# A change to a kernel

A Trainium2 kernel in Tile. Each change is traced through the code before it is run; then its result is given, and at the end why.

## The inputs

From the reference program:

~~~python
D_MODEL = 1024
BATCH = 1
SEQ = 512
DEPTH = 2
POOL_WIDTH = D_MODEL // 4
FOURIER_WIDTH = D_MODEL // 4
ATTN_WIDTH = D_MODEL // 2
POOL_WINDOWS = (2, 4, 8, 16)
N_POOL_GROUPS = len(POOL_WINDOWS)
POOL_GROUP_DIM = POOL_WIDTH // N_POOL_GROUPS
N_FOURIER_GROUPS = 4
FOURIER_GROUP_DIM = FOURIER_WIDTH // N_FOURIER_GROUPS
ATTN_HEADS = 4
ATTN_HEAD_DIM = ATTN_WIDTH // (2 * ATTN_HEADS)
ATTN_V_DIM = 2 * ATTN_HEAD_DIM
Q_BLOCK = 128
D_FF = 2816
IN_COLS = POOL_WIDTH + FOURIER_WIDTH + 3 * ATTN_WIDTH
NORM_EPS = 1e-6
N_MIXERS = 2
N_NSA_LAYERS = (DEPTH + 1) // 2
N_HGRN_LAYERS = DEPTH // 2
NSA_HEADS = 16
NSA_KV_GROUPS = 4
NSA_GROUP_SIZE = NSA_HEADS // NSA_KV_GROUPS
NSA_HEAD_DIM = D_MODEL // NSA_HEADS
NSA_Q_DIM = NSA_HEADS * NSA_HEAD_DIM
NSA_KV_DIM = NSA_KV_GROUPS * NSA_HEAD_DIM
NSA_IN_DIM = NSA_Q_DIM + 6 * NSA_KV_DIM + 3 * NSA_HEADS
CMP_BLOCK = 32
CMP_STRIDE = 16
SEL_BLOCK = 64
N_SELECT = 8
WINDOW = 512
Q_BLOCK_2 = 32
FORCED_SCORE = 1.0e4
def setup_inputs(seed=0):
    out = dict(first_inputs(seed))
    for name, value in second_inputs(seed + 1).items():
        if name != "x":
            out[name + "_2"] = value
    return out
def setup_inputs(seed=0):
    import zlib
    import numpy as np
    out = dict(_drawn_inputs(seed))
    spreads = {}
    factors = {'ada_b_2': 3.345,
     'norm_g_2': 4.691,
     'nsa_q_gain_2': 8.0,
     'nsa_k_gain_2': 8.0,
     'nsa_cmp_pe_2': 8.0,
     'hgrn_lower_bounds_2': 8.0,
     'hgrn_out_gain_2': 8.0}
    for name, (base, spread) in spreads.items():
        noise = np.random.default_rng([zlib.crc32(name.encode()), seed]).standard_normal(out[name].shape)
        drawn = base * np.exp(spread * noise) if base else spread * noise
        out[name] = jnp.asarray(drawn.astype(out[name].dtype))
    for name, factor in factors.items():
        out[name] = (out[name] * factor).astype(out[name].dtype)
    return out
~~~

## The kernel

This version passes the check below. Parts that the changes do not touch are left out, as marked.

~~~python
import math
from contextlib import ExitStack
import numpy as np
import concourse.bass as bass
import concourse.tile as tile
from concourse import mybir
from concourse.masks import make_identity
F32 = mybir.dt.float32
F32R = mybir.dt.float32r
I32 = mybir.dt.int32
AF = mybir.ActivationFunctionType
OP = mybir.AluOpType
AX = mybir.AxisListType
PSUM = bass.MemoryType.PSUM
P = 128
T = 512
D = 1024
KD = D // P
FF = 2816
EPS = 1e-6
DEPTH = 2
NB2 = 24
MRAW = 7
def constants():
# ... lines 25 to 30 left out
    for g in range(2):
        s = slice(64 * g, 64 * g + 64)
        ccs[0, s, s] = np.cos(ang64) * norm
        ccs[1, s, s] = -np.sin(ang64) * norm
    inv = np.zeros((2, P, T))
    for g, w in enumerate((2, 4, 8, 16)):
        left = w // 2
        right = w - 1 - left
        cnt = np.minimum(n + right + 1, T) - np.maximum(n - left, 0)
        inv[g // 2, 64 * (g % 2):64 * (g % 2) + 64] = (1.0 / cnt)[None]
    y = np.arange(7 * P)
    dist = -np.abs(np.arange(P)[:, None] - (y[None, :] - 3 * P))
    z = np.arange(5 * P)
    d = z - (P - 1)
# ... lines 45 to 59 left out
    out = {
        "k_tri": t[:, None] < t[None],
        "k_e128": np.tile(P * np.arange(32), (P, 1)),
        "k_tok": np.concatenate([tok, tok + T], 1) - 2047,
        "k_iota": np.tile(n, (P, 1)),
        "k_lvl": np.tile(np.stack(sm, 1), (4, 1, 1)),
# ... lines 66 to 68 left out
        "k_dft64": ccs,
        "k_inv": inv,
        "k_dist": dist,
    }
    return {k: np.ascontiguousarray(v, dtype=np.float32) for k, v in out.items()}
class Net:
    def __init__(self, tc, ctx, a):
        self.tc, self.nc, self.a = tc, tc.nc, a
        self.ctx = ctx
        self.sb = ctx.enter_context(tc.tile_pool(name="sb", bufs=1))
        self.ps = ctx.enter_context(tc.tile_pool(name="ps", bufs=1, space=PSUM))
        self.dram = ctx.enter_context(tc.tile_pool(name="dram", bufs=1, space=bass.MemoryType.DRAM))
        self.n = 0
        self.raw = {}
        self.routers, self.mods, self.yd, self.ahead = {}, {}, [], False
    def t(self, tag, shape=(P, T), dt=F32, bufs=1, pool=None):
        self.n += 1
        return (pool or self.sb).tile(list(shape), dt, tag=tag, name=f"{tag}_{self.n}", bufs=bufs)
    def p(self, tag, shape=(P, T)):
        self.n += 1
        bufs = {"mm": 3, "at": 3, "tr": 1, "ms": 1}[tag]
        return self.ps.tile(list(shape), F32, tag=tag, name=f"{tag}_{self.n}", bufs=bufs)
    def setup(self):
# ... lines 92 to 111 left out
        for l in range(DEPTH):
            for name in ("ffn1_norm", "mix_norm", "ffn2_norm"):
                put((name, l), a[name][l])
            put(("pool_scale", l), a["pool_scale"][l])
            put(("attn_head_norm", l), a["attn_head_norm"][l])
        put("final_norm", a["final_norm"])
# ... lines 118 to 135 left out
        t, at, _ = self.stacks[-1]
# ... lines 137 to 145 left out
    def flush(self):
        nc = self.nc
        t = self.stacks[-1][0]
        pt = self.p("ms")
        nc.tensor.transpose(pt[:, :P], t, self.ident)
        c = self.t(f"cols{len(self.stacks)}", (P, P))
        nc.vector.tensor_copy(c, pt[:, :P])
        self.stacks[-1][2] = c
    def col(self, name, k=0, n=1):
        i, at = self.col_at[name]
        return self.stacks[i][2][:, at + k:at + k + n]
    def rawtile(self, key, ap, kt, cols):
        if key not in self.raw:
            t = self.t("raw", (P, 2048), bufs=3)
            v = t[:, :kt * cols].rearrange("p (k n) -> p k n", k=kt)
            self.nc.sync.dma_start(v, ap.rearrange("(k p) n -> p k n", p=P))
            self.raw[key] = v
        return self.raw[key]
    def split(self, src, kt, cols):
        nc = self.nc
        hi = self.t("hi", (P, 1024), F32R, bufs=3)[:, :kt * cols].rearrange("p (k n) -> p k n", k=kt)
        lo = self.t("lo", (P, 1024), F32R, bufs=3)[:, :kt * cols].rearrange("p (k n) -> p k n", k=kt)
        nc.scalar.activation(hi, src, AF.Copy)
        nc.vector.tensor_tensor(lo, src, hi, op=OP.subtract)
        return hi, lo
    def wcols(self, name, w, c0, k0=0, kt=KD):
        u = c0 // 256 * 256
        n = min(256, w.shape[1] - u)
        r = self.rawtile((name, u, k0), w[k0 * P:(k0 + kt) * P, u:u + n], kt, n)
        m = min(P, w.shape[1] - c0)
        return self.split(r[:, :, c0 - u:c0 - u + m], kt, m)
    def mm3(self, out, lhs, rhs, first=True, last=True):
        nc = self.nc
        n = len(lhs)
        for k in range(n):
            (lh, ll), (rh, rl) = lhs[k], rhs[k]
            nc.tensor.matmul(out, lh, rh, start=first and k == 0, stop=False)
            nc.tensor.matmul(out, lh, rl, start=False, stop=False)
            nc.tensor.matmul(out, ll, rh, start=False, stop=last and k == n - 1)
    def lin_t(self, out, w, xs, first=True, last=True):
        hi, lo = w
        n = hi.shape[1]
        self.mm3(out, [(hi[:, k, :], lo[:, k, :]) for k in range(n)], xs, first, last)
    def stack(self, f, tag, bufs, pool, scale=None):
        nc = self.nc
        d = self.t("dup", (P, 544), bufs=2)[:, :T]
        for j in range(2):
            nc.sync.dma_start(d[64 * j:64 * j + 64, :], f)
        q = self.t(tag, dt=F32R, bufs=bufs, pool=pool)
        nc.scalar.activation(q, d, AF.Copy)
        nc.gpsimd.tensor_tensor(q[64:, :], d[64:, :], q[64:, :], op=OP.subtract)
        return q
# ... lines 198 to 201 left out
        at = 0
# ... lines 203 to 212 left out
    def score(self, out, q, ks, c, last=True):
        for x in range(2):
            self.nc.tensor.matmul(out, q, ks[x][:, c], start=x == 0, stop=last and x == 1)
    def rsqrt(self, out, src, tag, shape):
        nc = self.nc
        v = self.t(tag + "v", shape, bufs=2)
        h = self.t(tag + "h", shape, bufs=2)
        nc.vector.tensor_scalar(v, src, EPS, None, op0=OP.add)
        nc.vector.tensor_scalar(h.bitcast(I32), v.bitcast(I32), 1, None, op0=OP.arith_shift_right)
        nc.vector.tensor_scalar(out.bitcast(I32), h.bitcast(I32), -1, 0x5F3759DF, op0=OP.mult, op1=OP.add)
        for _ in range(3):
            nc.vector.tensor_tensor(h, out, out, op=OP.mult)
            nc.vector.scalar_tensor_tensor(h, h, -0.5, v, op0=OP.mult, op1=OP.mult)
            nc.vector.scalar_tensor_tensor(out, h, 1.5, out, op0=OP.add, op1=OP.mult)
    def rms_col(self, acc, weight):
        nc = self.nc
        pv = self.p("ms")
        for i in range(4):
            nc.tensor.matmul(pv[:, i:i + 1], acc[:, i * P:i * P + P], weight, start=True, stop=True)
        y = self.t("rcol", (P, 4), bufs=3)
        self.rsqrt(y, pv[:, :4], "rs", (P, 4))
        return y
    def rms_row(self, y, copy=True):
        nc = self.nc
        dg = self.t("tmp", bufs=6)
        for i in range(4):
            nc.vector.tensor_scalar(dg[:, i * P:i * P + P], self.ident, y[:, i:i + 1], None, op0=OP.mult)
        pb = self.p("ms")
        nc.tensor.matmul(pb, self.ones, dg, start=True, stop=True)
        if not copy:
            return pb
        rb = self.t("rb", bufs=2)
        nc.vector.tensor_copy(rb, pb)
        return rb
    def rms(self, acc, weight):
        y = self.rms_col(acc, weight)
        return self.rms_row(y), y
    def parts(self, src, scale, tag, bufs):
        nc = self.nc
        hi = self.t(tag + "h", src.shape, F32R, bufs=bufs)
        lo = self.t(tag + "l", src.shape, F32R, bufs=bufs)
        if scale is None:
            nc.scalar.activation(hi, src, AF.Copy)
            nc.vector.tensor_tensor(lo, src, hi, op=OP.subtract)
        else:
            nc.scalar.activation(hi, src, AF.Copy, scale=scale)
            nc.vector.scalar_tensor_tensor(lo, src, scale, hi, op0=OP.mult, op1=OP.subtract)
        return hi, lo
    def sumsq(self):
        return self.sumsqs((None,))[0]
    def sumsqs(self, gains):
        nc = self.nc
        accs = [None] * len(gains)
        for k in range(KD):
            for j, gain in enumerate(gains):
                s = self.t("tmp", bufs=6)
                nc.scalar.activation(s, self.xT[:, k, :], AF.Square, scale=1.0 if gain is None else self.col(gain, k))
                if accs[j] is None:
                    accs[j] = s
                else:
                    m = self.t("tmp", bufs=6)
                    nc.vector.tensor_tensor(m, accs[j], s, op=OP.add)
                    accs[j] = m
        return accs
    def enter(self, gain):
        xs = [self.parts(self.xT[:, k, :], self.col(gain, k), "x", 8) for k in range(KD)]
        rb, rc = self.rms(self.sumsq(), self.omean)
        return xs, rb, rc
    def load_x(self, x):
        nc = self.nc
        self.xT = self.t("xT", (P, KD, T))
        for i in range(4):
            r = self.t("raw", (P, 2048), bufs=3)[:, :D]
            nc.sync.dma_start(r, x[i * P:i * P + P, :])
            for h in range(2):
                pt = self.p("mm")
                for k in range(4):
                    c = (4 * h + k) * P
                    nc.tensor.transpose(pt[:, k * P:k * P + P], r[:, c:c + P], self.ident)
                nc.vector.tensor_copy(self.xT[:, 4 * h:4 * h + 4, i * P:i * P + P],
                                      pt.rearrange("p (k t) -> p k t", k=4))
    def store_x(self, out):
        nc = self.nc
        for i in range(4):
            r = self.t("raw", (P, 2048), bufs=3)[:, :D]
            for h in range(2):
                pt = self.p("mm")
                for k in range(4):
                    nc.tensor.transpose(pt[:, k * P:k * P + P], self.xT[:, 4 * h + k, i * P:i * P + P], self.ident)
                nc.vector.tensor_copy(r[:, h * T:h * T + T], pt)
            nc.sync.dma_start(out[i * P:i * P + P, :], r)
    def ffn(self, l, name, mod=None):
        nc, a = self.nc, self.a
        wg, wu, wd = (a[f"{name}_w_{s}"][l] for s in ("gate", "up", "down"))
        with self.tc.tile_pool(name=f"{name}{l}", bufs=1) as pool:
            bg = iter(())
            if mod is not None:
                bg = self.modulation(*mod, pool)
            xs, rb, _ = self.enter((f"{name}_norm", l))
            for c0, c1 in ((0, 6), (6, 12), (12, 18), (18, 22)):
                acts = []
                for f in range(c0, c1):
                    pg = self.p("mm")
                    self.lin_t(pg, self.wcols((name, l, "g"), wg, f * P), xs)
                    pu = self.p("mm")
                    self.lin_t(pu, self.wcols((name, l, "u"), wu, f * P), xs)
                    g = self.t("g", bufs=2, pool=pool)
                    nc.vector.tensor_tensor(g, pg, rb, op=OP.mult)
                    s = self.t("s", bufs=2, pool=pool)
                    nc.scalar.activation(s, g, AF.Silu)
                    u = self.t("u", bufs=2, pool=pool)
                    nc.vector.tensor_tensor(u, pu, rb, op=OP.mult)
                    nc.vector.tensor_tensor(u, s, u, op=OP.mult)
                    hi = self.t("ah", dt=F32R, bufs=8, pool=pool)
                    lo = self.t("al", dt=F32R, bufs=8, pool=pool)
                    nc.scalar.activation(hi, u, AF.Copy)
                    nc.vector.tensor_tensor(lo, u, hi, op=OP.subtract)
                    acts.append((hi, lo))
                    next(bg, None)
                for d in range(KD):
                    next(bg, None)
                    pd = self.p("mm")
                    self.lin_t(pd, self.wcols((name, l, "d"), wd, d * P, c0, c1 - c0), acts)
                    nc.vector.scalar_tensor_tensor(self.xT[:, d, :], pd, 0.5, self.xT[:, d, :],
                                                   op0=OP.mult, op1=OP.add)
            for _ in bg:
                pass
    def lam(self, l, lam_init):
        nc, a = self.nc, self.a
        v = self.t("tmp", bufs=6)[:, :256].rearrange("p (i d) -> p i d", i=4)
        for i, s in enumerate(("lam_q1", "lam_k1", "lam_q2", "lam_k2")):
            src = a[s][l]
            nc.sync.dma_start(v[:, i, :], bass.AP(src.tensor, src.offset, [[0, P], [1, 64]]))
        e = self.t("lame", (P, 2), bufs=1)
        j = self.t("tmp", bufs=6)[:, :64]
        for i in range(2):
            nc.vector.tensor_tensor_reduce(j, v[:, 2 * i, :], v[:, 2 * i + 1, :], 1.0, 0.0, OP.mult, OP.add,
                                           accum_out=e[:, i:i + 1])
        nc.scalar.activation(e, e, AF.Exp)
        n = self.t("lam", (P, 1), bufs=2)
        nc.vector.tensor_tensor(n, e[:, 1:2], e[:, 0:1], op=OP.subtract)
        nc.vector.tensor_scalar(n, n, -lam_init, None, op0=OP.add)
        return n
    def mixer(self, l):
        nc, a = self.nc, self.a
        w = a["w_in"][l]
        lam_init = 0.8 - 0.6 * math.exp(-0.3 * l)
        with self.tc.tile_pool(name=f"mix{l}", bufs=1) as pool:
            xs, rb, rc = self.enter(("mix_norm", l))
            nlam = self.lam(l, lam_init)
            dist = self.t("dist", (P, 7 * P), dt=F32R, pool=pool)
            dr = self.t("raw", (P, 2048), bufs=3)[:, :7 * P]
            nc.sync.dma_start(dr, a["k_dist"])
            nc.scalar.activation(dist, dr, AF.Copy)
            ys = [None] * 8
            v = self.t("v", (P, 4, T), pool=pool)
            heads = []
            for h in range(4):
                qk = []
                for s, c0, sc in (("q", 512, 0.125), ("k", 1024, 1.0)):
                    pt = self.p("mm")
                    self.lin_t(pt, self.wcols(("w_in", l), w, c0 + h * P), xs)
                    f = self.t("tmp", bufs=6)
                    nc.vector.scalar_tensor_tensor(f, pt, sc, rb, op0=OP.mult, op1=OP.mult)
                    for j in range(2):
                        r = slice(64 * j, 64 * j + 64)
                        if s == "q":
                            qk.append(self.stack(f[r], "qs", 4, pool))
                        else:
                            qk.append(self.double([f[r]], "kd", 4, pool))
                heads.append(qk)
                if h == 1:
                    for c in range(2):
                        self.mix_tok(("v", l, c), w, 1536 + 256 * c, xs, rc, v[:, :, 256 * c:256 * c + 256])
                if h >= 1:
                    self.diff_head(l, h - 1, heads[h - 1], dist, nlam, pool, v, ys, lam_init)
            self.diff_head(l, 3, heads[3], dist, nlam, pool, v, ys, lam_init)
            f = self.t("f", (P, 4, 256), pool=pool)
            self.mix_tok(("f", l), w, 256, xs, rc, f)
            self.fourier(l, f, pool, ys)
            self.pool_mix(l, w, xs, rb, pool, ys)
            wo = a["w_out"][l]
            for d in range(KD):
                pd = self.p("mm")
                self.lin_t(pd, self.wcols(("w_out", l), wo, d * P), ys)
                nc.vector.tensor_tensor(self.xT[:, d, :], pd, self.xT[:, d, :], op=OP.add)
    def mix_tok(self, key, w, c0, xs, rc, out, scale=1.0):
        nc = self.nc
        n = 256
        r = self.rawtile(key, w[:, c0:c0 + n], KD, n)
        wp = []
        for k in range(0, KD, 4):
            hi, lo = self.split(r[:, k:k + 4, :], 4, n)
            wp += [(hi[:, j, :], lo[:, j, :]) for j in range(4)]
        for i in range(4):
            pt = self.p("mm")
            lhs = [(h[:, i * P:i * P + P], o[:, i * P:i * P + P]) for h, o in xs]
            self.mm3(pt[:, :n], lhs, wp)
            nc.scalar.activation(out[:, i, :], pt[:, :n], AF.Copy, scale=scale if rc is None else rc[:, i:i + 1])
    def diff_head(self, l, h, qk, dist, nlam, pool, v, ys, lam_init):
        nc = self.nc
        slope = 2.0 ** (-8.0 * (h + 1) / 4)
        sid = self.t("sid", (P, P), dt=F32R, bufs=2, pool=pool)
        nc.scalar.activation(sid, self.ident, AF.Copy, scale=slope)
        at = self.t("attnT", (P, 4, T), bufs=1, pool=pool)
        for i in range(4):
            qs = slice(i * P, i * P + P)
            st = self.t("st", (P, 6), bufs=3, pool=pool)
            pr = []
            for j in range(2):
                s = self.p("at")
                self.score(s, qk[j][:, qs], qk[2 + j], slice(0, T), False)
                nc.tensor.matmul(s, sid, dist[:, (3 - i) * P:(3 - i) * P + T], start=False, stop=True)
                nc.vector.tensor_reduce(st[:, j:j + 1], s, axis=AX.X, op=OP.max, negate=True)
                e = self.t("e", bufs=4, pool=pool)
                nc.scalar.activation(e, s, AF.Exp, bias=st[:, j:j + 1], accum_out=st[:, 2 + j:3 + j])
                pr.append(e)
            nc.vector.reciprocal(st[:, 4:6], st[:, 2:4])
            nc.vector.tensor_tensor(st[:, 5:6], st[:, 5:6], nlam, op=OP.mult)
            nc.vector.tensor_scalar(pr[1], pr[1], st[:, 5:6], None, op0=OP.mult)
            nc.vector.scalar_tensor_tensor(pr[0], pr[0], st[:, 4:5], pr[1], op0=OP.mult, op1=OP.add)
            pt = self.p("tr")
            for k in range(4):
                nc.tensor.transpose(pt[:, k * P:k * P + P], pr[0][:, k * P:k * P + P], self.ident)
            nc.scalar.activation(at[:, :, qs], pt.rearrange("p (k t) -> p k t", k=4), AF.Copy)
        po = self.p("ms")
        for k in range(4):
            nc.tensor.matmul(po, v[:, k, h * P:h * P + P], at[:, k, :], start=k == 0, stop=k == 3)
        o = self.t("tmp", bufs=6)
        nc.scalar.activation(o, po, AF.Copy)
        sq = self.t("tmp", bufs=6)
        nc.scalar.activation(sq, o, AF.Square)
        rb = self.rms_row(self.rms_col(sq, self.ohead), False)
        g = self.t("hg", (P, 1), bufs=2, pool=pool)
        nc.vector.tensor_scalar(g, self.col(("attn_head_norm", l), h), 1.0 - lam_init, None, op0=OP.mult)
        nc.vector.scalar_tensor_tensor(o, o, g, rb, op0=OP.mult, op1=OP.mult)
        ys[4 + h] = self.parts(o, None, "x", 8)
    def fourier(self, l, f, pool, ys):
        nc, a = self.nc, self.a
        cs = self.t("ccs", (P, 2, P), pool=pool)
        nc.sync.dma_start(cs, a["k_dft64"].rearrange("s p n -> p s n"))
        fw = self.t("fw", (P, 2, 256), pool=pool)
        nc.sync.dma_start(fw, a["fourier_w"][l].rearrange("(k p) n -> p k n", p=P))
        tabs = []
        for s in range(2):
            r = self.t("raw", (P, 2048), bufs=3).rearrange("p (k n) -> p k n", k=4)
            nc.sync.dma_start(r, a["k_dft"][s].rearrange("(k p) n -> p k n", p=P))
            tabs.append(r)
        yt = []
        for c in range(2):
            py = self.p("ms")
            for s in range(2):
                pa = self.p("mm")
                for k in range(4):
                    nc.tensor.matmul(pa, f[:, k, c * P:c * P + P], tabs[s][:, k, :], start=k == 0, stop=k == 3)
                m = self.t("tmp", bufs=6)
                nc.scalar.activation(m, pa, AF.Copy)
                nc.tensor.matmul(py, cs[:, s, :], m, start=s == 0, stop=s == 1)
            y = self.t("tmp", bufs=6)
            nc.scalar.activation(y, py, AF.Copy)
            yt.append(y)
        for c in range(2):
            po = self.p("ms")
            for k in range(2):
                nc.tensor.matmul(po, fw[:, k, c * P:c * P + P], yt[k], start=k == 0, stop=k == 1)
            ys[2 + c] = self.parts(po, None, "x", 8)
    def pool_mix(self, l, w, xs, rb, pool, ys):
        nc, a = self.nc, self.a
        B = 8
        for c in range(2):
            bd = self.t("pw", (P, P), bufs=2, pool=pool)
            nc.vector.memset(bd, 0.0)
            for g in range(2):
                s = slice(64 * g, 64 * g + 64)
                nc.sync.dma_start(bd[s, s], a["pool_w"][l, 2 * c + g])
            inv = self.t("raw", (P, 2048), bufs=3)[:, :T]
            nc.sync.dma_start(inv, a["k_inv"][c])
            pt = self.p("mm")
            self.lin_t(pt, self.wcols(("w_in", l), w, c * P), xs)
            av = self.t("pa", (P, T + 2 * B), bufs=1, pool=pool)
            b = self.t("pb", (P, T + 2 * B), bufs=1, pool=pool)
            d = self.t("pd", (P, T + 2 * B), bufs=1, pool=pool)
            nc.vector.memset(av, 0.0)
            nc.vector.memset(b, 0.0)
            nc.vector.memset(d, 0.0)
            nc.vector.tensor_tensor(av[:, B:B + T], pt, rb, op=OP.mult)
            def add(o, i, r, dl, dr, e):
                lo, n = B - e, T + 2 * e
                nc.vector.tensor_tensor(o[r, lo:lo + n], i[r, lo + dl:lo + dl + n], i[r, lo + dr:lo + dr + n], op=OP.add)
            al, up = slice(0, P), slice(64, P)
            add(b, av, al, -1, 0, 7)
            if c == 0:
                add(d, b, up, -1, 1, 0)
                res = ((b, slice(0, 64)), (d, up))
            else:
                add(d, b, al, -1, 1, 6)
                add(b, d, al, -2, 2, 4)
                add(d, b, up, -4, 4, 0)
                res = ((b, slice(0, 64)), (d, up))
            m = self.t("tmp", bufs=6)
            for src, r in res:
                nc.vector.tensor_tensor(m[r, :], src[r, B:B + T], inv[r, :], op=OP.mult)
            nc.vector.tensor_tensor(m, m, av[:, B:B + T], op=OP.subtract)
            po = self.p("ms")
            nc.tensor.matmul(po, bd, m, start=True, stop=True)
            ys[c] = self.parts(po, self.col(("pool_scale", l), c), "x", 8)
    def final(self):
        nc = self.nc
        rb, _ = self.rms(self.sumsq(), self.omean)
        for k in range(KD):
            nc.vector.scalar_tensor_tensor(self.xT[:, k, :], self.xT[:, k, :], self.col("final_norm", k), rb,
                                           op0=OP.mult, op1=OP.mult)
    def final_enter(self, l, s):
        nc = self.nc
        m = self.mods[l, s]
        g = self.t("fgain", (P, KD))
        nc.vector.tensor_tensor(g, m[:, 24:32], self.col("final_norm", 0, KD), op=OP.mult)
        pv = self.p("ms")
        for j, acc in enumerate(self.sumsqs((None, "final_norm"))):
            for i in range(4):
                nc.tensor.matmul(pv[:, 4 * j + i:4 * j + i + 1], acc[:, i * P:i * P + P], self.omean, start=True, stop=True)
        y, z = (self.t("rcol", (P, 4), bufs=3) for _ in range(2))
        v = self.t("fms", (P, 4))
        self.rsqrt(y, pv[:, :4], "rs", (P, 4))
        nc.vector.tensor_tensor(v, pv[:, 4:8], y, op=OP.mult)
        nc.vector.tensor_tensor(v, v, y, op=OP.mult)
        self.rsqrt(z, v, "rs", (P, 4))
        nc.vector.tensor_tensor(z, z, y, op=OP.mult)
        rz = self.rms_row(z)
        ry = self.rms_row(y)
        xs = [self.modulate(k, g[:, k:k + 1], rz, m[:, k:k + 1]) for k in range(KD)]
        for k in range(KD):
            nc.vector.scalar_tensor_tensor(self.xT[:, k, :], self.xT[:, k, :], self.col("final_norm", k), ry,
                                           op0=OP.mult, op1=OP.mult)
        return xs
    def modulate(self, k, gain, rb, shift):
        nc = self.nc
        h = self.t("tmp", bufs=6)
        nc.vector.scalar_tensor_tensor(h, self.xT[:, k, :], gain, rb, op0=OP.mult, op1=OP.mult)
        hi = self.t("xh", (P, T), F32R, bufs=8)
        lo = self.t("xl", (P, T), F32R, bufs=8)
        nc.scalar.activation(hi, h, AF.Identity, bias=shift)
        nc.vector.scalar_tensor_tensor(lo, h, shift, hi, op0=OP.add, op1=OP.subtract)
        return hi, lo
    def modulation(self, l, s, pool):
        nc, a = self.nc, self.a
        if not hasattr(self, "cond"):
            self.cond = self.t("cond", (P, KD))
            nc.scalar.activation(self.cond, self.col("c", 0, KD), AF.Silu)
        w = a["ada_w_2"][l, s]
        m = self.t(f"mod{l}{s}", (P, 32))
        self.mods[l, s] = m
        for c in range(3):
            acc = self.t("macc", (P, 1024), bufs=1, pool=pool)
            for k in range(KD):
                r = self.t("araw", (P, 1024), bufs=2, pool=pool)
                nc.sync.dma_start(r, w[k * P:(k + 1) * P, c * 1024:(c + 1) * 1024])
                cd = self.cond[:, k:k + 1]
                if k == 0:
                    nc.vector.tensor_scalar(acc, r, cd, None, op0=OP.mult)
                else:
                    nc.vector.scalar_tensor_tensor(acc, r, cd, acc, op0=OP.mult, op1=OP.add)
                yield
            pm = self.p("ms")
            for k in range(KD):
                nc.tensor.matmul(pm[:, k:k + 1], acc[:, k * P:k * P + P], self.ones[:, :1], start=True, stop=True)
            i = (l * 2 + s) * 24 + 8 * c
            nc.vector.tensor_tensor(m[:, 8 * c:8 * c + 8], pm[:, :8], self.col("ada_b", i, 8), op=OP.add)
            yield
        nc.vector.scalar_tensor_tensor(m[:, 24:32], m[:, 8:16], 1.0, self.col("norm_g", (l * 2 + s) * 8, 8),
                                       op0=OP.add, op1=OP.mult)
    def enter2(self, l, s, rb=None):
        m = self.mods[l, s]
        if rb is None:
            rb, _ = self.rms(self.sumsq(), self.omean)
        return [self.modulate(k, m[:, 24 + k:25 + k], rb, m[:, k:k + 1]) for k in range(KD)]
    def add_gated(self, name, wo, ys, m, l):
        nc = self.nc
        pl = self.p("tr") if l in self.routers else None
        for d in range(KD):
            pd = self.p("mm")
            self.lin_t(pd, self.wcols((name,), wo, d * P), ys)
            if d and pl is not None:
                self.logits(pl, l, d - 1)
            nc.vector.scalar_tensor_tensor(self.xT[:, d, :], pd, m[:, 16 + d:17 + d], self.xT[:, d, :],
                                           op0=OP.mult, op1=OP.add)
        return pl
    def logits(self, pl, l, k):
        for i in range(4):
            self.nc.tensor.matmul(pl[:, 20 * i:20 * i + 20], self.xT[:, k, i * P:i * P + P], self.routers[l][0][:, k, :],
                                  start=k == 0 and i == 0, stop=k == KD - 1 and i == 3)
    def bias_line(self):
        nc, a = self.nc, self.a
        hot = self.t("raw", (P, 2048), bufs=3)[:33, :5 * P]
        nc.sync.dma_start(hot, a["k_hot"])
        rel = self.t("rel", (33, 16))
        nc.vector.memset(rel, 1.0)
        nc.sync.dma_start(rel[:32, :], a["rel_bias_2"])
        line = self.t("raw", (P, 2048), bufs=3)[:16, :5 * P]
        for c0, n in ((0, T), (T, P)):
            pt = self.p("ms")
            nc.tensor.matmul(pt[:16, :n], rel, hot[:, c0:c0 + n], start=True, stop=True)
            nc.vector.tensor_copy(line[:, c0:c0 + n], pt[:16, :n])
        self.line = self.dram.tile([16, 5 * P], F32, name="line_d")
        nc.sync.dma_start(self.line, line)
    def expand(self, y, pool):
        nc = self.nc
        rx = self.t("tmp", bufs=6).rearrange("p (i j d) -> p i j d", i=4, j=2)
        nc.vector.tensor_copy(rx, y.rearrange("p (i j) -> p i j", j=2).unsqueeze(3).to_broadcast([P, 4, 2, 64]))
        pt = self.p("tr")
        for i in range(4):
            nc.tensor.matmul(pt[:, i * P:i * P + P], rx[:, i].rearrange("p j d -> p (j d)"), self.ident,
                             start=True, stop=True)
        return pt
    def half_norm(self, fs, pool):
        nc = self.nc
        pv = self.p("ms")
        n = 8 * len(fs)
        for c, f in enumerate(fs):
            sq = self.t("tmp", bufs=6)
            nc.scalar.activation(sq, f, AF.Square)
            for i in range(4):
                nc.tensor.matmul(pv[:, 8 * c + 2 * i:8 * c + 2 * i + 2], sq[:, i * P:i * P + P], self.ohalf,
                                 start=True, stop=True)
        y = self.t("hn", (P, n), bufs=2, pool=pool)
        self.rsqrt(y, pv[:, :n], "hn", (P, n))
        return [y[:, 8 * c:8 * c + 8] for c in range(len(fs))]
    def nsa(self, xs):
        nc, a = self.nc, self.a
        m = self.mods[0, 0]
        w = a["nsa_w_in_2"][0]
        key = ("nsa_in",)
        ys = []
        with self.tc.tile_pool(name="nsa", bufs=1) as pool:
            kf = []
            for c0 in (1536, 2048):
                for c in range(2):
                    pt = self.p("mm")
                    self.lin_t(pt, self.wcols(key, w, c0 + c * P), xs)
                    f = self.t("kf", bufs=4, pool=pool)
                    nc.scalar.activation(f, pt, AF.Copy)
                    kf.append(f)
            for c, y in enumerate(self.half_norm(kf, pool)):
                rb = self.expand(y, pool)
                nc.vector.scalar_tensor_tensor(kf[c], kf[c], self.col("ks_gain" if c < 2 else "kw_gain"), rb,
                                               op0=OP.mult, op1=OP.mult)
            with self.tc.tile_pool(name="cmp", bufs=1) as cpool:
                kch, vc = self.compress(w, xs, pool, cpool)
            if (0, 1) in self.mods:
                self.router(0)
            vs = self.t("vs", (P, 4, 256), pool=pool)
            vw = self.t("vw", (P, 4, 256), pool=pool)
            self.mix_tok(("nsa", "vs"), w, 1792, xs, None, vs)
            self.mix_tok(("nsa", "vw"), w, 2304, xs, None, vw)
            pt = self.p("mm")
            self.lin_t(pt[:48, :], self.wcols(key, w, 2560), xs)
            gl = self.t("tmp", bufs=6)
            nc.scalar.activation(gl[:48, :], pt[:48, :], AF.Copy)
# ... lines 671 to 675 left out
            qg = self.t("qg", (P, 1), pool=pool)
            nc.vector.tensor_scalar(qg, self.col("q_gain"), 0.125, None, op0=OP.mult)
            qf = []
            for g in range(4):
                qs = []
                for c in range(2):
                    pt = self.p("mm")
                    self.lin_t(pt, self.wcols(key, w, (2 * g + c) * P), xs)
                    f = self.t("qf", bufs=8, pool=pool)
                    nc.scalar.activation(f, pt, AF.Copy)
# ... lines 686 to 690 left out
            with self.tc.tile_pool(name="att", bufs=1) as apool:
                self.fill(apool)
                for g in range(4):
# ... lines 694 to 696 left out
                    for t in range(2 * g, 2 * g + 2):
                        q = [self.stack(qf[t][64 * j:64 * j + 64], "qs", 4, apool) for j in range(2)]
                        self.nsa_pair(t, q, ks, kw, vs, vw, vc, gates, pool, apool, ys)
            ys = [self.parts(o, None, "x", 8) for o in ys]
        return self.add_gated("nsa_out", a["nsa_w_out_2"][0], ys, m, 0)
    def compress(self, w, xs, pool, cpool):
        nc, a = self.nc, self.a
        out = []
        for s in range(2):
            k2 = self.t("k2", (P, 4, T), bufs=1, pool=cpool)
            for c in range(2):
                pt = self.p("mm")
                self.lin_t(pt, self.wcols(("nsa_in",), w, 1024 + 256 * s + c * P), xs)
                f = self.t("tmp", bufs=6)
                nc.scalar.activation(f, pt, AF.Copy)
# ... lines 712 to 724 left out
            for i in range(16):
                nc.tensor.matmul(pp[:64, :1], w1[:, i, :], self.col("pe", 16 * s + i), start=i == 0, stop=i == 15)
            b = self.t("cb", (64, 1), bufs=2, pool=pool)
            nc.vector.tensor_copy(b, pp[:64, :1])
            act = self.t("tmp", bufs=6)[:64, :124]
            nc.scalar.activation(act, pc[:64, :124], AF.Silu, bias=b)
            if s == 0:
# ... lines 732 to 743 left out
                nc.vector.scalar_tensor_tensor(kn[:, :, :31], kc.rearrange("p (g n) -> p g n", g=4),
                                               self.col("kc_gain")[:64], y.rearrange("p (g n) -> p g n", g=4),
                                               op0=OP.mult, op1=OP.mult)
                out.append(kn)
# ... lines 748 to 754 left out
        return out
    def nsa_pair(self, t, q, ks, kw, vs, vw, vc, gates, qpool, pool, ys):
        nc = self.nc
        g = t // 2
        toep = []
        self.turn = 2 * t
        for j in range(2):
# ... lines 762 to 764 left out
            toep.append(b)
        po = self.p("tr")
        for i in range(4):
            n, ncmp = (i + 1) * P, 8 * (i + 1) - 1
# ... lines 769 to 823 left out
            for j in range(2):
                nc.tensor.matmul(po[64 * j:64 * j + 64, cs], vc[:ncmp, g, :], tc_[:ncmp, j * P:j * P + P],
                                 start=True, stop=False)
            for b0 in range(0, len(blocks), 4):
# ... lines 828 to 835 left out
                for x, (j, src, v) in enumerate(blocks[b0:b0 + 4]):
                    nc.tensor.matmul(po[64 * j:64 * j + 64, cs], v, tb[:, x * P:x * P + P], start=False,
                                     stop=b0 + x >= len(blocks) - 2)
        o = self.t("qf", bufs=8, pool=qpool)
        nc.scalar.activation(o, po, AF.Copy)
        ys.append(o)
    def hgrn_ahead(self):
        w = self.a["hgrn_w_in_2"][0]
        self.rawtile((("hgrn_in",), 1024, 0), w[:, 1024:1280], KD, 256)
        self.rawtile((("hgrn_in",), 0, 0), w[:, 0:256], KD, 256)
        self.rawtile(("hgrn", "v", 0), w[:, 2048:2304], KD, 256)
        self.ahead = self.wcols(("hgrn_in",), w, 1024), self.wcols(("hgrn_in",), w, 0)
    def hgrn(self, rb=None):
# ... lines 849 to 851 left out
        key = ("hgrn_in",)
        ys = []
        with self.tc.tile_pool(name="hgrn", bufs=1) as pool:
            xs = self.enter2(1, 0, rb)
            df = self.t("lbd", (P, 8), pool=pool)
            nc.vector.tensor_tensor(df, self.col("bounds", 8, 8), self.col("bounds", 0, 8), op=OP.subtract)
            lb = self.t("lb", (P, 8), pool=pool)
            nc.scalar.activation(lb, df, AF.Sigmoid, scale=-1.0)
            hl = self.t("hl", (P, 2, 8), pool=pool)
            for j, c in enumerate((0.5, -0.5)):
                nc.vector.tensor_scalar(hl[:, j, :], lb, 1.0 - 2.0 ** -24, c, op0=OP.min, op1=OP.mult)
            og = self.t("og", (P, 1), pool=pool)
            nc.vector.tensor_scalar(og, self.col("out_gain"), 0.5, None, op0=OP.mult)
            lvl = self.t("lvl", (P, 6, 32), pool=pool)
            nc.sync.dma_start(lvl, a["k_lvl"])
# ... lines 867 to 873 left out
            def proj(c0, first=None):
                pt = self.p("mm")
                self.lin_t(pt, first or self.wcols(key, w, c0), xs)
                th = self.t("tmp", bufs=6)
                nc.scalar.activation(th, pt, AF.Tanh, scale=0.5)
                return pt, th
            first, self.ahead = self.ahead or (None, None), False
            for p in range(4):
                ks, qs = [], []
                f = self.t("f", (P, 2, T), bufs=1, pool=pool)
                for h in (2 * p, 2 * p + 1):
                    _, th = proj(1024 + h * P, None if h else first[0])
                    k = self.t("k", bufs=4, pool=pool)
                    nc.scalar.activation(k, th, AF.Identity, scale=hl[:, 1, h:h + 1], bias=hl[:, 0, h:h + 1])
                    ks.append(k)
                    nc.scalar.activation(f[:, h % 2, :], k, AF.Copy, scale=-1.0, bias=1.0)
                lf = self.t("lf", (P, 2, T), bufs=1, pool=pool)
                nc.scalar.activation(lf, f, AF.Ln)
# ... lines 892 to 896 left out
                v = self.t("v", (P, 4, 256), bufs=2, pool=pool)
                self.mix_tok(("hgrn", "v", 2 * p), w, 2048 + 2 * p * P, xs, None, v, 0.5)
                for j in range(2):
                    h = 2 * p + j
                    cum = self.t("cum", bufs=3, pool=pool)
                    nc.vector.tensor_tensor_scan(cum, scan, lf[:, j, :], 0.0, op0=OP.mult, op1=OP.add)
                    if h == 1 and (1, 1) in self.mods:
                        self.router(1)
                    ys.append(self.hgrn_head(qs[j], ks[j], f[:, j, :], cum, v[:, :, j * P:j * P + P], ats[j], lvl, og, pool))
                for j in range(2):
                    h = 2 * p + j
                    pt, th = proj(3072 + h * P)
                    nc.vector.scalar_tensor_tensor(th, th, 1.0, pt, op0=OP.add, op1=OP.mult)
                    nc.vector.tensor_tensor(ys[h], ys[h], th, op=OP.mult)
            ys = [self.parts(y, None, "x", 8) for y in ys]
        return self.add_gated("hgrn_out", a["hgrn_w_out_2"][0], ys, m, 1)
    def hgrn_head(self, q, k, f, cum, v, at, lvl, og, pool):
        nc = self.nc
        ad = self.t("ad", (P, 4, 32), bufs=2, pool=pool)
        nc.gpsimd.memset(ad, 0.0)
        def mask(i, pg):
            nc.vector.copy_predicated(ad, lvl[:, i:i + 1, :].to_broadcast([P, 4, 32]).bitcast(I32),
                                      pg[:, :P].rearrange("p (c t) -> p c t", c=4))
        def small(pg, lhs, rhs):
            for x in range(16):
                r = slice(32 * x, 32 * x + 32)
                nc.tensor.matmul(pg[32 * (x % 4):32 * (x % 4) + 32, 32 * (x // 4):32 * (x // 4) + 32],
                                 lhs[:, r], rhs[:, r], start=True, stop=True)
# ... lines 925 to 932 left out
        for i, b in enumerate((64, 32, 16, 8, 4, 2)):
            n = T // (2 * b)
            shape = [P, n, b]
            def half(t, j):
                return t.rearrange("p (n h b) -> p n h b", h=2, b=b)[:, :, j, :]
            cm = cum.rearrange("p (n c) -> p n c", c=2 * b)[:, :, b - 1:b]
            e = self.t("lv", bufs=4, pool=pool)
            if b == 64:
                neg = self.t("neg", (P, 4), bufs=2, pool=pool)
                nc.vector.tensor_scalar(neg, cm.rearrange("p n c -> p (n c)"), -1.0, None, op0=OP.mult)
                for c in range(4):
                    nc.scalar.activation(half(e, 0)[:, c], half(cum, 0)[:, c], AF.Exp, scale=-1.0, bias=cm[:, c])
                    nc.scalar.activation(half(e, 1)[:, c], half(cum, 1)[:, c], AF.Exp, bias=neg[:, c:c + 1])
            else:
# ... lines 947 to 980 left out
        for c in range(3):
            cs = slice(c * P, c * P + P)
            nc.scalar.activation(lk[:, cs], cum[:, cs], AF.Exp, scale=-1.0, bias=cum[:, c * P + P - 1:c * P + P])
        nc.vector.tensor_tensor(lk[:, :3 * P], k[:, :3 * P], lk[:, :3 * P], op=OP.mult)
        pk = self.p("at")
# ... lines 986 to 988 left out
        nc.scalar.activation(kt, pk[:, :3 * P], AF.Copy)
        po = self.p("tr")
        st = None
        for c in range(4):
            cs = slice(c * P, c * P + P)
            nc.tensor.matmul(po[:, cs], v[:, c, :], at[:, c, :], start=True, stop=c == 0)
            if c:
                nc.tensor.matmul(po[:, cs], st, qi[:, cs], start=False, stop=True)
            if c < 3:
                pu = self.p("ms")
# ... lines 999 to 1005 left out
        o = self.t("y", bufs=8, pool=pool)
        nc.scalar.activation(o, po, AF.Copy)
        sq = self.t("tmp", bufs=6)
        nc.scalar.activation(sq, o, AF.Square)
        rb = self.rms_row(self.rms_col(sq, self.ohead), False)
        nc.vector.scalar_tensor_tensor(o, o, og, rb, op0=OP.mult, op1=OP.mult)
        return o
    def fill(self, pool):
        nc = self.nc
        self.yd = [self.dram.tile([2 * T, D], F32, name=f"yd{l}") for l in range(DEPTH)]
        z = self.t("zero", (P, D), pool=pool)
        nc.gpsimd.memset(z, 0.0)
        for y in self.yd:
            for i in range(8):
                nc.sync.dma_start(y[i * P:(i + 1) * P, :], z)
# ... lines 1021 to 1036 left out
    def first_max(self, x, m, pool, out):
        v = self.nc.vector
        e, c = (self.t(n, (P, 4, 4), bufs=2, pool=pool) for n in ("fme", "fmc"))
        v.tensor_tensor(e, x, m.unsqueeze(2).to_broadcast([P, 4, 4]), op=OP.is_equal)
        v.tensor_tensor_scan(c.rearrange("p i e -> p (i e)"), self.seg, e.rearrange("p i e -> p (i e)"), 0.0,
                             op0=OP.mult, op1=OP.add)
        v.scalar_tensor_tensor(out, c, 1.0, e, op0=OP.is_equal, op1=OP.mult)
# ... lines 1044 to 1046 left out
        def t(name, *shape):
            return self.t(name, (P,) + shape, bufs=1, pool=pool)
# ... lines 1049 to 1089 left out
        v.tensor_scalar(nb, cnt, float(P), None, op0=OP.is_gt)
# ... lines 1091 to 1097 left out
        slot, s, spk = t("slot", 4, 16), t("slots", 8), t("spk", 2, 4, 16)
        v.scalar_tensor_tensor(slot, rank3, float(P), x.unsqueeze(1).to_broadcast([P, 4, 16]), op0=OP.is_ge, op1=OP.mult)
        v.tensor_tensor(slot, slot, rank3, op=OP.add)
        v.tensor_tensor(slot, slot, e128[:, :16].unsqueeze(1).to_broadcast([P, 4, 16]), op=OP.add)
        v.tensor_tensor(spk, hots, slot.unsqueeze(1).to_broadcast([P, 2, 4, 16]), op=OP.mult)
        v.tensor_reduce(s, spk.rearrange("p k i e -> p (k i) e"), axis=AX.X, op=OP.add)
        si = self.t("si", (P, 2, 8), I32, bufs=1, pool=pool)
        pb = t("pb", 2, 8)
# ... lines 1106 to 1150 left out
        of = t("of", 8)
# ... lines 1152 to 1162 left out
    def moe(self, l, pl):
# ... lines 1164 to 1167 left out
        with self.tc.tile_pool(name=f"moe{l}", bufs=1) as pool:
# ... lines 1169 to 1185 left out
            hd = self.dram.tile([T, D], F32, name=f"hd{l}")
            yd = self.yd[l]
            for i in range(4):
                ht = self.t("ye", (P, D), bufs=2, pool=pool)
                for x in range(2):
                    pt = self.p("mm")
                    for k in range(4):
                        c = 4 * x + k
                        nc.tensor.matmul(pt[:, k * P:k * P + P], self.xT[:, c, i * P:i * P + P], dg[:, c * P:c * P + P],
                                         start=True, stop=True)
                    nc.scalar.activation(ht[:, x * T:x * T + T], pt, AF.Copy, scale=y[:, i:i + 1])
                nc.gpsimd.tensor_tensor(ht, ht, sr, op=OP.add)
                nc.sync.dma_start(hd[i * P:i * P + P, :], ht)
# ... lines 1199 to 1229 left out
    def more(self, j, oi, ti, tf, ws, iota, xe, hd, w, m, pool):
        nc = self.nc
        ci = self.t("oci", (P, 1), I32, pool=pool)
        nc.vector.tensor_copy(ci, ti[:, bass.ds(j + 16, 1)])
        cf = self.t("ocf", (P, 2), pool=pool)
        nc.vector.tensor_copy(cf[:, 0:1], tf[:, bass.ds(j + 16, 1)])
        nc.vector.tensor_copy(cf[:, 1:2], ws[:, bass.ds(j + 16, 1)])
        ec = self.t("oe", (1, 1), I32, pool=pool)
        nc.vector.tensor_copy(ec, oi[0:1, bass.ds(j, 1)])
        e = nc.values_load(ec[0:1, 0:1], engines=[mybir.EngineType.SP], min_val=0, max_val=15)
        ye = self.expert(xe, ci, cf[:, 1:2], hd, [x[bass.ds(e, 1)].rearrange("e k n -> (e k) n") for x in w], pool, True)
        self.add_rows(ye, cf[:, 0:1], iota, m)
# ... lines 1242 to 1254 left out
    def mraw(self, pool):
        x = self.turn
        self.turn += 1
        return self.t("raw", (P, 2048), bufs=3) if x % (3 + MRAW) < 3 and not self.ahead else self.t("mraw", (P, 2048), bufs=MRAW, pool=pool)
    def mpiece(self, w, k0, c0, pool):
        t = self.mraw(pool).rearrange("p (k n) -> p k n", k=4)
        self.nc.sync.dma_start(t, w[k0 * P:(k0 + 4) * P, c0:c0 + T].rearrange("(k p) n -> p k n", p=P))
        return t
    def mparts(self, w, k0, c0, pool):
        nc = self.nc
        r = self.mpiece(w, k0, c0, pool)
        out = []
        if not self.ahead:
            hi, lo = (self.t(n, (P, 1024), F32R, bufs=3).rearrange("p (k n) -> p k n", k=2) for n in ("hi", "lo"))
            nc.scalar.activation(hi, r[:, :2, :], AF.Copy)
            nc.vector.tensor_tensor(lo, r[:, :2, :], hi, op=OP.subtract)
            out = [(hi[:, z, :], lo[:, z, :]) for z in range(2)]
        return out + [self.parts(r[:, z, :], None, "x", 8) for z in range(len(out), 4)]
    def expert(self, xe, tcol, scale, hd, ws, pool, parts=False):
        nc = self.nc
        w1, w3, w2 = ws
# ... lines 1276 to 1290 left out
        for w in (w1, w3):
            po = self.p("mm")
            for k0 in (0, 4):
                wp = self.mparts(w, k0, 0, pool)
                self.mm3(po, xp[k0:k0 + 4], wp, k0 == 0, k0 == 4)
            ph.append(po)
        s = self.t("tmp", bufs=6)
        nc.scalar.activation(s, ph[0], AF.Silu)
# ... lines 1299 to 1306 left out
        ap = [(hi[:, k * P:k * P + P], lo[:, k * P:k * P + P]) for k in range(4)]
        ye = self.t("ye", (P, D), bufs=2, pool=pool) if not parts else [self.t(n, (P, 1024), F32R, bufs=3) for n in ("hi", "lo")]
        for c in range(2):
            po = self.p("mm")
            self.mm3(po, ap, self.mparts(w2, 0, c * T, pool))
            if not parts:
                nc.scalar.activation(ye[:, c * T:c * T + T], po, AF.Copy, scale=scale)
            else:
                cs = slice(c * T, c * T + T)
                nc.scalar.activation(ye[0][:, cs], po, AF.Copy, scale=scale)
                nc.vector.scalar_tensor_tensor(ye[1][:, cs], po, scale, ye[0][:, cs], op0=OP.mult, op1=OP.subtract)
        return ye
ALL = ("ffn1_0", "mix_0", "ffn2_0", "ffn1_1", "mix_1", "ffn2_1", "final", "nsa_0", "moe_0", "hgrn_1", "moe_1")
def body(ctx, tc, a, out, stages=ALL):
# ... lines 1321 to 1325 left out
    if len(ffns) < len(need):
        with tc.tile_pool(name="mod", bufs=1) as pool:
# ... lines 1328 to 1331 left out
    rb = None
    for s in stages:
# ... lines 1334 to 1349 left out
        else:
# ... lines 1351 to 1355 left out
            if not net.yd:
                with tc.tile_pool(name="zero", bufs=1) as pool:
# ... lines 1358 to 1360 left out
def kernel(**inputs):
# ... lines 1362 to 1368 left out
    for k, v in given.items():
        arrays[f"in_{k}_dram"] = v
        aps[k] = nc.dram_tensor(f"in_{k}_dram", v.shape, mybir.dt.from_np(v.dtype), kind="ExternalInput").ap()
    out = nc.dram_tensor("out_0_dram", (T, D), F32, kind="ExternalOutput").ap()
# ... lines 1373 to 1377 left out
~~~

## The check

Each version is built for the chip and then run in the instruction-level simulator with its race detector on. The run must end, and the outputs must be finite and agree with the reference within bounds. A version can fail by a data race, a semaphore race, a deadlock, NaN or inf, wrong values, a read of memory that it has not written, or a refusal by the build. The simulator fills memory that was never written with NaN and refuses most reads of bytes that still belong to an earlier tile. Tile gives a tile its slot at its first write; tiles of one tag take their slots in the order in which the code first writes them, while other ready work may be reordered; a deadlock over slots is found when the kernel is built. The race detector takes semaphore waits and drains, with what follows from them, as order. Queue order serves between TensorE's matmuls and transposes, except in the row-tile case below; on another engine it does not order a compute instruction's write after an earlier compute instruction's read, whatever the distance. It also counts as data races, when nothing orders them, two engines on one PSUM bank and 32-partition quadrant, reads included; two matmuls from different row tiles of one tiling mode into one bank and quadrant; and two Pool instructions in which different Q7 cores both read or both write the same 16 partitions, the cores being counted from each operand's start partition. A wait on an engine's compute instruction covers its earlier compute instructions. Most reads of SBUF or PSUM bytes last written under another tensor's name are refused, padding included.

## Change 1, to the kernel above

~~~diff
--- before.py
+++ after.py
@@ -384,13 +384,14 @@
                 if h == 1:
                     for c in range(2):
                         self.mix_tok(("v", l, c), w, 1536 + 256 * c, xs, rc, v[:, :, 256 * c:256 * c + 256])
+                if h == 2:
+                    self.pool_mix(l, w, xs, rb, pool, ys)
                 if h >= 1:
                     self.diff_head(l, h - 1, heads[h - 1], dist, nlam, pool, v, ys, lam_init)
             self.diff_head(l, 3, heads[3], dist, nlam, pool, v, ys, lam_init)
             f = self.t("f", (P, 4, 256), pool=pool)
             self.mix_tok(("f", l), w, 256, xs, rc, f)
             self.fourier(l, f, pool, ys)
-            self.pool_mix(l, w, xs, rb, pool, ys)
             wo = a["w_out"][l]
             for d in range(KD):
                 pd = self.p("mm")
~~~

### Trace

1. The diff, hunk by hunk.
- Added: `self.pool_mix(l, w, xs, rb, pool, ys)` at `h == 2`, ahead of `diff_head` for head 1. It touches tags "pw", "raw", "hi", "lo", "pa", "pb", "pd", "tmp", "xh"/"xl" (8 slots each), and PSUM "mm" and "ms". It writes `ys[0]` and `ys[1]`.
- Removed: the same call after `fourier`.

2. Who holds "xh"/"xl" in `mixer`? `enter` runs `xs = [self.parts(..., "x", 8) for k in range(KD)]` with KD = 8. `parts` allocates `tag + "h"` and `tag + "l"` with `bufs=8`. So `xs` holds all 8 slots of each tag. Every `lin_t(..., xs)` and `mix_tok(..., xs, ...)` reads all eight pairs, and `mm3` reads both hi and lo. No slot frees until the last projection that reads `xs` has run on that pair.

3. How does the passing code survive, given that `diff_head` ends with `ys[4 + h] = self.parts(o, None, "x", 8)`? The write order on "xh" is xs0..7, ys4, ys5, ys6, ys7, ys2, ys3, ys0, ys1.
- ys4 is written in code at h = 1, while readers of `xs` follow at h = 2, h = 3, in `mix_tok(("f", l), ...)` and in `pool_mix`.
- That write is parked until the last reader ends. Its source `o` is an SBUF "tmp" tile.
- Four heads park four `o` tiles in 6 "tmp" slots, which leaves two for rotation.
- `po` is copied out by `nc.scalar.activation(o, po, AF.Copy)`. The third "ms" tile is consumed by `scalar_tensor_tensor(o, o, g, rb, ...)`. The "ms" slot is free again after each head.
- `fourier` parks `po` ("ms") on ys2. The readers of `xs` left by then are `pool_mix`'s two `lin_t`, which need "mm", "raw", "hi" and "lo", and no "ms". They complete, `xs` frees, and the parked writes drain.

The passing order works because no reader of `xs` depends on a parked "ms" tile.

4. New order, h = 2, `pool_mix` c = 0. `po = self.p("ms")`, `nc.tensor.matmul(po, bd, m, ...)`, then `ys[c] = self.parts(po, ..., "x", 8)`. Both instructions of `parts` read `po` directly from PSUM and write a new "xh"/"xl" tile, the tenth in order, after ys4. They are parked until `xs` frees, and `"ms": 1` means the only "ms" slot stays held until then.

5. Everything later on "ms" is therefore blocked until `xs` frees.
- c = 1: `lin_t` and the window sums can run. The matmul into the second `po` has no slot, so `m` holds a "tmp" slot.
- `diff_head` for head 1: the score loop uses "at", "tr", "e" and "st" and fills `at` ("attnT", `bufs=1`). Then `po = self.p("ms")` cannot be written, so the four matmuls reading `at[:, k, :]` never run and the "attnT" slot is not released.

6. Can the remaining readers of `xs` finish regardless? They are the q and k projections at h = 3 and `mix_tok` for f.
- `stack(f[r], "qs", 4, pool)` takes two tiles per head. Head 2's pair needs head 0's release, which has happened. Head 3's pair needs head 1's release. Head 1's scores need no "ms", so those slots come free.
- "kd" is allocated in `double`, whose body is left out; nothing is assumed about it.
- The `lin_t` at h = 3 needs "mm" and a "tmp" tile `f`. Held "tmp" slots are head 0's `o` and `m` of c = 1, so slots are available by count.

7. The count is not sufficient, because tiles of one tag are first written in code order. The "tmp" order after c = 1's `m` is head 1's `o`, head 1's `sq`, the `dg` of `rms_row`, then `f` for q at h = 3 and `f` for k at h = 3.
- `o` is first written by the copy from head 1's `po`, which is blocked (step 5). So neither `f` at h = 3 can be written.
- The two `pt` tiles of h = 3 stay held, 2 of the 3 "mm" slots. Their matmuls can run, so those reads of `xs` do finish.

8. That leaves `mix_tok(("f", l), ...)` with one "mm" slot. Each trip i = 0..3 is evacuated by an activation into `out[:, i, :]`, tag "f", with no "tmp" involved. One slot can cycle through all four trips. Its weights need "raw" (3 slots) and two "hi"/"lo" pairs (3 slots). Both `inv` tiles were released by the multiplies into `m`, and the `wcols` splits by their matmuls. The expected cycle does not close: the last reader of `xs` completes.

9. The drain. ys4 takes a slot and ys0 frees "ms". c = 1's `po` runs and ys1 follows, then head 1's `po`, `o` and `sq`, both `f`, and heads 2 and 3. `fourier` gives ys2 and ys3. That makes eight `ys` tiles in eight slots, all read by `w_out`.

10. Values. `pool_mix` reads `xs`, `rb` ("rb", 2 slots, no new allocation in `mixer` because `rms_row` is called with `copy` False) and `col`, all written before the loop. The `rawtile` key (("w_in", l), 0, 0) is distinct from the q/k keys at 512..1280. `ys` is indexed, so its order is unchanged. The tags and sizes are the same, and no manual waits move.

11. Weighing. The riskiest new access is `parts(po, ...)` holding the single "ms" slot. It is closed only by `mix_tok`'s `nc.scalar.activation(out[:, i, :], pt[:, :n], ...)` cycling the one spare "mm" slot. The margin is a single slot and `double` is unprinted, so a build-time deadlock is the remaining risk. On the printed lines the version should pass.

Verdict before the run: it passes the check (chance of passing: 57 in 100).

### Result

The version deadlocked.

~~~text
DeadlockException: Deadlock detected!
Tile pa_653_3550 (needed by I-3553, InstMemset from kernel.py::496) is waiting for a slot of tag 'pa' of pool 'mix0' (bufs=1); all of that tag's slots are held by pa_641_3496.
Tile pb_654_3551 (needed by I-3554, InstMemset from kernel.py::497) is waiting for a slot of tag 'pb' of pool 'mix0' (bufs=1); all of that tag's slots are held by pb_642_3497.
Tile pd_655_3552 (needed by I-3555, InstMemset from kernel.py::498) is waiting for a slot of tag 'pd' of pool 'mix0' (bufs=1); all of that tag's slots are held by pd_643_3498.
Tile raw_638_3466 (needed by I-3467, InstDMACopy from kernel.py::161) is waiting for a slot of tag 'raw' of pool 'sb' (bufs=3); all of that tag's slots are held by raw_616_3368, raw_625_3413, raw_636_3463.
Tile xh_613_3363 (needed by I-3365, InstActivation from kernel.py::255) is waiting for a slot of tag 'xh' of pool 'sb' (bufs=8); all of that tag's slots are held by xh_476_2704, xh_478_2708, xh_480_2712, xh_482_2716, xh_484_2720, xh_486_2724, xh_488_2728, xh_490_2732.
Tile hg_789_4090 (needed by I-4091, InstTensorScalarPtr from kernel.py::448) is waiting for a slot of tag 'hg' of pool 'mix0' (bufs=2); all of that tag's slots are held by hg_695_3710, hg_751_3944.
Tile attnT_717_3807 (needed by I-3832, InstActivation from kernel.py::438) is waiting for a slot of tag 'attnT' of pool 'mix0' (bufs=1); all of that tag's slots are held by attnT_661_3573.
Tile tr_729_3852 (needed by I-3853, InstMatmult from kernel.py::437) is waiting for a slot of tag 'tr' of pool 'ps' (bufs=1); all of that tag's slots are held by tr_723_3827.
If the tiles on a line above must be live at the same time, raise bufs= for their tag or give some of them another tag.
  line 1374, in kernel: with tile.TileContext(nc) as tc, ExitStack() as ctx:
~~~

## Trying a fix

The message's `raw` line is the root. Counting `self.n` from xh_613 (head 0's `ys[4]`), raw_616 and raw_625 are the q and k weights fetched at h = 2. Each is 256 columns wide, so `rawtile` also serves h = 3 from them. raw_636 is `inv` of c = 0; raw_638 is `pool_mix`'s weight tile, without a slot. raw_636 waits for the multiply into `m`, hence for `pt`, hence for raw_638. raw_616 and raw_625 wait for h = 3's splits, whose "hi"/"lo" tiles come after `pool_mix`'s in code order. The cycle closes; step 8 missed it. pa_641 holds its slot in consequence. The added `if h == 2:` set it off. A repair must place the call after h = 3's splits; h = 1 would park "ms" before two more heads' projections.

~~~diff
--- before.py
+++ after.py
@@ -385,5 +385,5 @@
                     for c in range(2):
                         self.mix_tok(("v", l, c), w, 1536 + 256 * c, xs, rc, v[:, :, 256 * c:256 * c + 256])
-                if h == 2:
+                if h == 3:
                     self.pool_mix(l, w, xs, rb, pool, ys)
                 if h >= 1:
~~~

At h = 3 both shared weight tiles have had their last split before `pool_mix` asks for "raw", so two `inv` tiles and one weight tile fit three slots. The call still precedes two heads. Its `po` parks the only "ms" slot, but the sole later reader of `xs`, `mix_tok` for f, needs neither "ms" nor "tmp". About four "tmp" slots are held. The unprinted `double` and its "kd" count remain the risk; passing is likely. Chance of passing: 85 in 100.

The patched version passed the check.

The run confirms that taking the "raw" tiles after h = 3's splits removes the deadlock; the patched version was not run on a chip. The patch cures the fault. It gives up placing the call before head 1's `diff_head`, and `po` still holds the "ms" slot until `xs` frees. "A repair must place the call after h = 3's splits" is too strong: another tag for `inv` would also break this cycle. The count from raw_625 to raw_636 passes through the left-out lines of `double`; counted back from pa_641 on printed lines alone, raw_638 is the weight tile and raw_636 is `inv`. In the patched order `mix_tok` for f is not the sole reader of `xs` after c = 0's `po`: c = 1's `lin_t` reads it too, and it also needs neither "ms" nor "tmp". By the printed lines three "tmp" slots stay held at that point: the `o` tiles of heads 0 and 1, and c = 1's `m`.

## Why change 1 failed

The rule that decides the case is the check's own: tiles of one tag are first written in code order, so a tile cannot get its slot before an earlier one of its tag has been written. A slot whose next reader must split into a later "hi"/"lo" tile therefore cannot free while an earlier split is stuck. Before the change, `pool_mix` ran after the shared q and k tiles had had their last read, so "raw" had room.

On a chip. The build stops while the instructions are being ordered, so no program exists and nothing reaches a chip.

The trace in hindsight. No step counted live "raw" tiles at h = 2. Step 5 said "c = 1: `lin_t` and the window sums can run", and step 8 said "Both `inv` tiles were released by the multiplies into `m`". Both assumed that `pool_mix` got its weights. It never did, even for c = 0.

Step 10 noted that the key is "distinct from the q/k keys" and stopped. A distinct key means one more slot, while `u = c0 // 256 * 256` keeps two held for the next head.

Step 7 applied the first-write order to "tmp" but not to "hi"/"lo", so "Their matmuls can run" is false, and neither `pt` of h = 3 is ever written. Step 4's hold on "ms" is never reached in the failing version, and c = 1's `m` never takes the "tmp" slot that steps 5 and 6 give it. Head 1's `po` is blocked, as step 5 says, but by the first-write order on "ms", behind a `po` that is never written. The patched version keeps that parked `po`, with the projections of h = 3 now ahead of it, and passes. Step 8's conclusion that "the last reader of `xs` completes" is false as well: the "xh" line shows all eight `xs` tiles still held. The drain in step 9 never begins. Step 11 looked for the risk in the "ms" slot and in `double`; the cycle lies in printed lines, so "On the printed lines the version should pass" is false.

To carry over. When a call moves into a loop whose tiles are cached across trips, list per shared tag the tiles with a later reader, add those the call needs at once, and compare with `bufs`. Before counting on a later reader to free a slot, check the first-write order of every tag that reader writes.
